# A change to a kernel

A Trainium2 kernel in raw Bass. Each change is traced through the code before it is run; then its result is given, and at the end why.

## The inputs

From the reference program:

~~~python
D_MODEL = 1024
BATCH = 1
SEQ = 512
DEPTH = 2
DEC_BATCH = 8
DEC_SEQ = 1
PAST_LEN = 4096
PAGE_SIZE = 128
D_MIX = D_MODEL
POOL_WIDTH = D_MIX // 4
POOL_WINDOWS = (2, 4, 8, 16)
POOL_GROUPS = len(POOL_WINDOWS)
POOL_GROUP_DIM = POOL_WIDTH // POOL_GROUPS
POOL_STATE = max(POOL_WINDOWS) - 1
MLSTM_WIDTH = D_MIX // 2
MLSTM_HEADS = 4
MLSTM_HEAD_DIM = MLSTM_WIDTH // MLSTM_HEADS
MLSTM_CHUNK = 128
GMLP_WIDTH = D_MIX // 4
GMLP_GROUPS = 4
GMLP_GROUP_DIM = GMLP_WIDTH // GMLP_GROUPS
GMLP_CHUNK = 128
D_IN = POOL_WIDTH + 4 * MLSTM_WIDTH + 2 * MLSTM_HEADS + 2 * GMLP_WIDTH
D_FF = 2816
N_EXPERTS = 8
TOP_K = 2
D_FF_EXPERT = 1408
PLE_DIM = 256
N_DENSE = (DEPTH + 1) // 2
N_MOE = DEPTH // 2
RMS_EPS = 1e-6
kernel_name = "hybrid_pool_mlstm_gmlp_decoder_step"
~~~

The reference program's inputs, by name, type and shape:

~~~text
x_prompt: float32 [1, 512, 1024]
x_sample: float32 [8, 1, 1024]
state_pool: float32 [2, 8, 15, 256]
state_mlstm_C: float32 [2, 8, 4, 128, 128]
state_mlstm_n: float32 [2, 8, 4, 128]
state_mlstm_m: float32 [2, 8, 4]
p_prompt: float32 [2, 1, 512, 256]
p_sample: float32 [2, 8, 1, 256]
norm_mix_pre: float32 [2, 1024]
norm_mix_post: float32 [2, 1024]
norm_ffn_pre: float32 [2, 1024]
norm_ffn_post: float32 [2, 1024]
norm_ple: float32 [2, 1024]
w_in: float32 [2, 1024, 2824]
pool_w: float32 [2, 4, 64, 64]
pool_scale: float32 [2, 256]
mlstm_b_i: float32 [2, 4]
mlstm_b_f: float32 [2, 4]
mlstm_norm_w: float32 [2, 512]
gmlp_norm_w: float32 [2, 256]
gmlp_ws: float32 [2, 4, 128, 128]
gmlp_bs: float32 [2, 4, 128]
w_out: float32 [2, 1024, 1024]
ffn_w_gate: float32 [1, 1024, 2816]
ffn_w_up: float32 [1, 1024, 2816]
ffn_w_down: float32 [1, 2816, 1024]
moe_router_w: float32 [1, 1024, 8]
moe_router_b: float32 [1, 8]
moe_w_gate: float32 [1, 8, 1024, 1408]
moe_w_up: float32 [1, 8, 1024, 1408]
moe_w_down: float32 [1, 8, 1408, 1024]
ple_w_gate: float32 [2, 1024, 1024]
ple_w_proj: float32 [2, 256, 1024]
~~~

## The kernel

This version passes the check below. Parts that the changes do not touch are left out, as marked.

~~~python
import concourse.bass as bass
from concourse import mybir
from contextlib import ExitStack
f32 = mybir.dt.float32
f32r = mybir.dt.float32r
u32 = mybir.dt.uint32
ACT = mybir.ActivationFunctionType
ALU = mybir.AluOpType
AXX = mybir.AxisListType.X
P = 128
DEPTH, DM, SEQ, NB = 2, 1024, 512, 8
TOK = SEQ + NB
HALF = TOK // 2
DC = DM // P
TT = SEQ // P
H, DH = 4, 128
NE, FS = 8, 1408
FCH = FS // P
KMAX = FCH
# ... lines 20 to 27 left out
Z_POOL, Z_Q, Z_K, Z_V, Z_O, Z_GU, Z_GV = 0, 2, 6, 10, 14, 18, 20
WIN_P, WOUT_P, GU_P, DOWN_P, PLE_P = 11, 4, 11, 4, 8
CAP = 160
CAP2 = CAP - P
# ... lines 32 to 34 left out
def win_base(L):
    return 0 if L == 0 else ple_base(0) + PLE_P
def wout_base(L):
    return win_base(L) + WIN_P
def ffn_base(L):
    return wout_base(L) + WOUT_P
def ple_base(L):
    return ffn_base(L) + SLICES[L] * (GU_P + DOWN_P)
# ... lines 43 to 47 left out
def build(nc, A, O):
    ctx = ExitStack()
    with ctx:
        def sb(name, shape, dt=f32):
            return ctx.enter_context(nc.sbuf_tensor(name, shape, dt))
        def sem(name):
            return ctx.enter_context(nc.semaphore(name))
        x = sb("x", [P, DC, TOK])
        with nc.sbuf_tensor("z_before_xg", [P, 8 * TOK], f32), \
                nc.sbuf_tensor("xg", [P, DC, 2, CAP], f32r) as xg:
            pass
        zreg = sb("zreg", [P, 23 * TOK])
# ... lines 60 to 66 left out
        ut = z[:, 17:19]
# ... lines 68 to 73 stand in the diff
                nc.sbuf_tensor("h_lo", [P, DC, TOK], f32r) as h_lo:
            pass
        ra = sb("region_a", [P, 2 * DC * TOK])
# ... lines 77 to 82 stand in the diff
        with nc.sbuf_tensor("gu_hi", [P, FCH, TOK], f32r) as gu_hi, \
                nc.sbuf_tensor("gu_lo", [P, FCH, TOK], f32r) as gu_lo:
            pass
        y_hi = sb("y_hi", [P, DC, TOK], f32r)
        y_lo = sb("y_lo", [P, DC, TOK], f32r)
        rb = sb("region_b", [P, 2 * (FCH - DC) * TOK])
        EXT = PST + SEQ
        with nc.sbuf_tensor("p_hi", [P, 2, TOK], f32r) as p_hi, \
# ... lines 91 to 105 stand in the diff
        bdw = sb("bdw", [P, 2, P])
        gate_b = sb("gate_b", [H, 2, DEPTH])
        sg_b = sb("sg_b", [P, 2, DEPTH, 2])
        bsr = sb("bsr", [4, DEPTH, P])
# ... lines 110 to 186 left out
        xslot = nc.dram_tensor("xslot", ((NE + 1) * CAP, DM), f32).ap()
# ... lines 188 to 194 stand in the diff
        x_in, c_in, w_small = sem("x_in"), sem("c_in"), sem("w_small")
# ... lines 196 to 208 left out
        m_out = sem("m_out")
# ... lines 210 to 232 left out
        yx_t, ys_ok, y_stored, cb_a, cb_b, cb_t, cb_acc = (
            sem(s) for s in ("yx_t", "ys_ok", "y_stored", "cb_a", "cb_b", "cb_t", "cb_acc"))
# ... lines 235 to 237 left out
        yt_t, yt_ev, out_st = sem("yt_t"), sem("yt_ev"), sem("out_st")
# ... lines 239 to 244 stand in the diff
        def _(sp):
            tokp = A["x_prompt"][0].rearrange("(t p) c -> p t c", p=P)
# ... lines 247 to 298 stand in the diff
                    sp.dma_start(O["y_prompt"][0, t * P:(t + 1) * P, :], y_tok[:, t % 2, :]).then_inc(y_st[t % 2], 16)
                else:
                    sp.dma_start(O["y_sample"][:, 0, :], y_tok[0:NB, t % 2, :]).then_inc(y_st[t % 2], 16)
            sp.wait_ge(y_st[0], 16 * 3)
            sp.wait_ge(y_st[1], 16 * 2)
        @block.gpsimd
        def _(pool):
            pool.dma_start(const[:, :], A["shape_constants"]).then_inc(c_in, 16)
# ... lines 307 to 348 left out
            for L in range(DEPTH):
# ... lines 350 to 378 left out
                src = 0
                for g, w in enumerate(WINDOWS):
# ... lines 381 to 386 left out
                    src = 1 - src
# ... lines 388 to 422 left out
                for h in range(H):
                    hn = H * L + h
                    for i in range(TT):
# ... lines 426 to 428 left out
                        pool.affine_select(out=E[:, i % 2, 0:P], in_=E[:, i % 2, 0:P], compare_op=ALU.is_ge, fill=0.0,
                                           base=0, pattern=[[1, P]], channel_multiplier=-1).then_inc(e_mask, 1)
# ... lines 431 to 458 left out
                if L:
# ... lines 460 to 468 left out
                    def load_slots(at):
                        pool.dma_start(xs[:, 0, :], xslot[bass.ds(at, P), :]).then_inc(xs_in, 16)
                        pool.dma_start(xs[0:CAP2, 1, :], xslot[bass.ds(at + P, CAP2), :]).then_inc(xs_in, 16)
                    load_slots(0)
                    with pool.Fori(0, NE) as e:
# ... lines 474 to 481 stand in the diff
                        if t >= 2:
                            pool.wait_ge(cb_b, t - 1)
                        for k in range(2):
                            pool.indirect_dma_start(out=yrow[0:n, t % 2, k, :], out_offset=None, in_=yslot[:, :],
# ... lines 486 to 488 left out
            pool.wait_ge(out_st, 16 * 5 * DEPTH)
            pool.wait_ge(m_out, 16 * 2 * DEPTH)
# ... lines 491 to 493 left out
        def _(pe):
# ... lines 495 to 508 left out
            def norm(N):
                for c in range(DC):
                    pe.wait_ge(sq_ready, N * DC + c + 1)
# ... lines 512 to 523 stand in the diff
                        mm(o, whk, two(rhs_hi[:, k])[:, a], st, False)
                        mm(o, whk, two(rhs_lo[:, k])[:, a], False, False)
                    for a in range(2):
# ... lines 527 to 539 stand in the diff
                pe.wait_ge(gw_lo, L + 1)
# ... lines 541 to 682 left out
                if L:
# ... lines 684 to 710 left out
                    def slots_in(e, k, first=False):
# ... lines 712 to 716 left out
                        nc.tensor.transpose(aux[:, k % 2, P:CAP], xs[0:CAP2, 1, k * P:(k + 1) * P],
                                            ident[0:CAP2, 0:CAP2]).then_inc(xg_t, 1)
                    def rows_out(e, d):
                        pe.wait_ge(pair_free[d % 2], e * (GU_P + DOWN_P) + (ffn_base(1) + GU_P + d // 2 + 1))
                        if d >= 2:
# ... lines 722 to 751 stand in the diff
                            if d:
                                rows_out(e, d - 1)
# ... lines 754 to 760 stand in the diff
                        for a in range(2):
# ... lines 762 to 770 stand in the diff
                        n = P if t < TT else NB
# ... lines 772 to 790 left out
            pe.wait_ge(ple_x, DC * DEPTH)
# ... lines 792 to 799 left out
# ... lines 800 to 829 stand in the diff
# ... lines 830 to 832 left out
            def norm(N, src, ready):
# ... lines 834 to 858 left out
            for L in range(DEPTH):
# ... lines 860 to 868 left out
                act.drain()
                nc.scalar.activation(rows[:, R_F], rows[:, R_F], ACT.Identity, bias=gate_b[:, 1, L:L + 1])
                act.drain()
                nc.scalar.activation(rows[:, R_EM], rows[:, R_F], ACT.Abs)
                act.drain()
                nc.scalar.activation(rows[:, R_EM], rows[:, R_EM], ACT.Exp, scale=-1.0)
                act.drain()
                nc.scalar.activation(rows[:, R_EM], rows[:, R_EM], ACT.Ln, bias=one[0:H]).then_inc(gate_l1, 1)
                def take_z(s, q, i):
# ... lines 878 to 884 stand in the diff
# ... lines 885 to 956 left out
                for h in range(H):
# ... lines 958 to 962 left out
# ... lines 963 to 973 stand in the diff
                    cp(p_hi[:, j, SEQ:TOK], aux[:, 3, 0:NB]).then_inc(p_hi_ok, 1)
                act.wait_ge(pair_free[0], ffn_base(L))
                act.wait_ge(pair_free[1], ffn_base(L))
# ... lines 977 to 979 left out
                if L:
                    act.wait_ge(rt_max, 1)
                    nc.scalar.activation(gwt[:, :, 1], gwt[:, :, 1], ACT.Sigmoid).then_inc(rt_e, 1)
                    act.wait_ge(rt_t, 1)
                    cp(grow[:, 0:SEQ], aux[0:NE, 3, :])
                    act.drain()
                    cp(grow[:, SEQ:TOK], aux[0:NE, 2, 0:NB]).then_inc(rt_row, 1)
# ... lines 987 to 993 stand in the diff
                                act.wait_ge(pe_slab, q * 2 + 1)
                                if slots:
                                    act.wait_ge(pair_free[0], q + 1)
                                    ins = nc.scalar.activation(sg[:, 0:CAP], sg[:, 0:CAP], ACT.Silu)
                                else:
                                    ins = nc.scalar.activation(two(sg), lin[:, 0:2, 0:HALF], ACT.Silu)
                                ins.then_inc(silu_ok, 1)
                            else:
                                act.wait_ge(pair_free[1], q + 1)
                                if slots:
                                    ins = cp(gs[:, bass.ds(i, 1), 0].rearrange("p a t -> p (a t)"), gt[:, 0:CAP])
# ... lines 1005 to 1014 stand in the diff
                        rows_b(e, DC - 1)
                    def rows_b(e, d):
# ... lines 1017 to 1034 stand in the diff
                        if t >= 2:
# ... lines 1036 to 1038 left out
                else:
                    for e in range(SLICES[0]):
                        b = ffn_base(0) + e * (GU_P + DOWN_P)
                        def take_gu0(s, q, i):
                            if s == 0:
                                act.wait_ge(pe_slab, q * 2 + 1)
                                nc.scalar.activation(two(sg), lin[:, 0:2, 0:HALF], ACT.Silu).then_inc(pair_free[0], 1)
# ... lines 1046 to 1053 stand in the diff
                norm(5 * L + 4, x, (x_upd, DC * (2 * L + 1)))
                round_h(3 * L + 2)
                def take_ple(s, q, i):
                    if s == 0:
                        act.wait_ge(pe_slab, q * 2 + 1)
# ... lines 1059 to 1065 stand in the diff
                if t >= 2:
# ... lines 1067 to 1069 left out
        def _(dve):
            def tt(out, a, b, op):
# ... lines 1072 to 1090 stand in the diff
                def scaled(c):
                    stt(ht[:, c % 2], x[:, c], cols[:, w + c:w + c + 1], rn, ALU.mult, ALU.mult).then_inc(ht_ready, 1)
                scaled(0)
                for c in range(DC):
# ... lines 1095 to 1102 left out
                    tt(h_lo[:, c], ht[:, c % 2], h_hi[:, c].bitcast(f32), ALU.subtract).then_inc(h_ready, 1)
# ... lines 1104 to 1108 left out
            def add_rows(t):
                n = P if t < TT else NB
                dve.wait_ge(cb_t, t + 1)
# ... lines 1112 to 1118 stand in the diff
                dve.wait_ge(gw_ok, L + 1)
# ... lines 1120 to 1126 stand in the diff
                tt(rows[:, R_M, SEQ:TOK], tsm[:, :], rows[:, R_IG, SEQ:TOK], ALU.max).then_inc(gate_scan, 1)
                dve.wait_ge(pool_win, L + 1)
                dve.wait_ge(pool_t, L + 1)
                for g, w in enumerate(WINDOWS):
# ... lines 1131 to 1133 left out
                dve.drain()
# ... lines 1135 to 1173 left out
                for h in range(H):
# ... lines 1175 to 1184 left out
                    tt(D[:, h, 0:SEQ], D[:, h, 0:SEQ], aux[:, 3, :], ALU.max).then_inc(nd_max, 1)
# ... lines 1186 to 1192 left out
                dve.wait_ge(y_hi_ok, L + 1)
# ... lines 1194 to 1200 stand in the diff
                    tt(p_lo[:, j, SEQ:TOK], aux[:, 3, 0:NB], p_hi[:, j, SEQ:TOK].bitcast(f32), ALU.subtract).then_inc(p_ok, 1)
# ... lines 1202 to 1205 left out
                if L == 0:
                    nc.vector.tensor_copy(rwh[:, :, :], rwf[:, :, :])
                    dve.drain()
                    tt(rwl[:, :, :], rwf[:, :, :], rwh[:, :, :].bitcast(f32), ALU.subtract).then_inc(rw_lo, 1)
# ... lines 1210 to 1261 left out
                if L:
                    def both(out, s):
                        return nc.vector.tensor_reduce(out, lin[:, 2 * s, 0:2 * CAP].rearrange("p (a t) -> p t a", a=2),
                                                       AXX, ALU.add)
# ... lines 1266 to 1272 stand in the diff
                                if slots:
                                    dve.wait_ge(pe_slab, q * 2 + 1)
                                    both(sg[:, 0:CAP], 0).then_inc(pair_free[0], 1)
                                return
                            dve.wait_ge(pe_slab, q * 2 + 2)
                            if slots:
                                both(gt[:, CAP:2 * CAP], 1)
                                dve.drain()
                            dve.wait_ge(silu_ok, e * GU_P + (i + 1))
                            if slots:
                                tt(gt[:, 0:CAP], sg[:, 0:CAP], gt[:, CAP:2 * CAP], ALU.mult).then_inc(pair_free[1], 1)
# ... lines 1284 to 1289 stand in the diff
                                src, hi, lo = gt, gu_hi[:, bass.ds(i, 1)], gu_lo[:, bass.ds(i, 1)]
# ... lines 1291 to 1300 stand in the diff
                                if d >= 2:
                                    dve.wait_ge(yx_t, e * DC + (d - 1))
                                both(ytb[:, s], s).then_inc(pair_free[s], 1)
                            else:
# ... lines 1305 to 1317 stand in the diff
                        stt(ctok[0:n, t % 2, :], yrow[0:n, t % 2, 1, :], gwt[0:n, t, 1:2], ctok[0:n, t % 2, :], ALU.mult, ALU.add).then_inc(cb_b, 1)
# ... lines 1319 to 1321 left out
                else:
                    for e in range(SLICES[0]):
                        b = ffn_base(0) + e * (GU_P + DOWN_P)
                        def take_gu0(s, q, i):
                            if s == 0:
# ... lines 1327 to 1332 stand in the diff
                               gu_hi[:, bass.ds(i, 1)].rearrange("p a t -> p (a t)").bitcast(f32), ALU.subtract).then_inc(gu_ok, 1)
                        def take_down0(s, q, i):
# ... lines 1335 to 1342 stand in the diff
                make_h(3 * L + 2, 64 + 8 * L)
                def take_ple(s, q, i):
                    if s == 0:
# ... lines 1346 to 1356 stand in the diff
        "ffn_w_up", "ffn_w_down", "moe_router_w", "moe_router_b", "moe_w_gate", "moe_w_up", "moe_w_down",
        "ple_w_gate", "ple_w_proj"]
_OUTS = [("y_prompt", (1, SEQ, DM)), ("y_sample", (NB, 1, DM)),
         ("new_pool_prompt", (DEPTH, 1, PST, 256)), ("new_C_prompt", (DEPTH, 1, H, DH, DH)),
# ... lines 1361 to 1364 left out
def kernel(**inputs):
# ... lines 1366 to 1376 left out
    for g, w in enumerate(WINDOWS):
        rows, j = slice(64 * (g % 2), 64 * (g % 2) + 64), g // 2
# ... lines 1379 to 1381 left out
    arrays, A, O = {}, {}, {}
    for name in _INS + ["shape_constants"]:
        a = np.ascontiguousarray(const if name == "shape_constants" else inputs[name])
        arrays[f"in_{name}"] = a
        A[name] = nc.dram_tensor(f"in_{name}", a.shape, mb.dt.from_np(a.dtype), kind="ExternalInput").ap()
    for name, shape in _OUTS:
        O[name] = nc.dram_tensor(f"out_{name}", shape, mb.dt.float32, kind="ExternalOutput").ap()
# ... lines 1389 to 1391 left out
~~~

## The check

Each version is built for the chip and then run in the instruction-level simulator with its race detector on. The run must end, and the outputs must be finite and agree with the reference within bounds. A version can fail by a data race, a semaphore race, a deadlock, NaN or inf, wrong values, a read of memory that it has not written, or a refusal by the build. The simulator fills memory that was never written with NaN and refuses most reads of bytes that still belong to an earlier tile.

## Change 1, to the kernel above

~~~diff
--- before.py
+++ after.py
@@ -68,6 +68,7 @@
         p_tok = zreg[:, 19 * TOK:19 * TOK + 5 * PLE].rearrange("p (t c) -> p t c", c=PLE)
         gb = z[:, 22]
         xs = zreg[:, 17 * TOK:17 * TOK + 2 * DM].rearrange("p (a c) -> p a c", c=DM)
+        ys0 = zreg[:, 8 * TOK + 2 * DC * CAP:8 * TOK + 2 * DC * CAP + DM]
         x_tok = zreg[:, 0:5 * DM].rearrange("p (t c) -> p t c", c=DM)
         y_tok = zreg[:, 0:2 * DM].rearrange("p (t c) -> p t c", c=DM)
         with nc.sbuf_tensor("h_hi", [P, DC, TOK], f32r) as h_hi, \
@@ -77,6 +78,8 @@
         with nc.sbuf_tensor("gs", [P, FCH, 2, CAP], f32r) as gs:
             pass
         with nc.sbuf_tensor("htok", [P, 5, DM], f32) as htok:
+            pass
+        with nc.sbuf_tensor("rows", [H, 6, TOK], f32) as rows:
             pass
         with nc.sbuf_tensor("yrow", [P, 2, 2, DM], f32) as yrow, nc.sbuf_tensor("ctok", [P, 2, DM], f32) as ctok:
             pass
@@ -91,15 +94,16 @@
                 nc.sbuf_tensor("p_lo", [P, 2, TOK], f32r) as p_lo:
             pass
         rc = sb("region_c", [P, 2, 2, EXT])
-        wst = sb("wst", [P, 2, KMAX * P])
-        whi = sb("whi", [P, 2, KMAX * P], f32r)
-        wlo = sb("wlo", [P, 2, KMAX * P], f32r)
-        with nc.sbuf_tensor("ys", [P, 2, DM], f32) as ys, nc.sbuf_tensor("ytb", [P, 2, CAP], f32) as ytb:
+        with nc.sbuf_tensor("wlo", [P, 4, KMAX * P], f32r) as wlo:
             pass
-        rows = sb("rows", [H, 6, TOK])
+        wst = sb("wst", [P, 4, KMAX * P])
+        whi = sb("whi", [P, 4, KMAX * P], f32r)
+        ytb = sb("ytb", [P, 2, CAP])
         const = sb("const", [P, NCONST])
         cols = sb("cols", [P, 96])
         colrows = ra[0:96, 0:P]
+        with nc.sbuf_tensor("ys1", [P, DM], f32) as ys1:
+            pass
         gwf = sb("gwf", [P, DC * GW + 92])
         gwh = sb("gwh", [P, DC * GW + 92], f32r)
         gwl = sb("gwl", [P, DC * GW + 92], f32r)
@@ -188,7 +192,7 @@
         yslot = nc.dram_tensor("yslot", (NSLOT + 1, DM), f32).ap()
         lin = ctx.enter_context(nc.psum_tensor("lin", [P, 4, 512], f32))
         aux = ctx.enter_context(nc.psum_tensor("aux", [P, 4, 512], f32))
-        staged = [sem("staged0"), sem("staged1")]
+        staged = [sem(f"staged{n}") for n in range(4)]
         hi_done, lo_done = sem("hi_done"), sem("lo_done")
         pe_slab = sem("pe_slab")
         pair_free = [sem("pair_free0"), sem("pair_free1")]
@@ -239,6 +243,25 @@
         y_st = [sem("y_st0"), sem("y_st1")]
         ctx.enter_context(nc.allow_non_contiguous_dma(reason="per-head rows and state columns are a few words each"))
         block = ctx.enter_context(nc.Block())
+        def pair_loop(eng, base, pairs, par, body):
+            turns = (pairs - 1) // 2
+            if isinstance(base, int) and base == 0:
+                body(0, 0, 0)
+                body(1, 1, 1)
+                first = 1
+            else:
+                first = 0
+            if turns - first > 1:
+                with eng.Fori(first, turns) as j:
+                    for a in range(2):
+                        body(j * 2 + (base + a), j * 2 + a, (par + a) % 2)
+                done = 2 * turns
+            else:
+                done = 2 * first
+            for i in range(done, pairs):
+                body(base + i, i, (par + i) % 2)
+        def expert_par(a):
+            return (ffn_base(1) + a * (GU_P + DOWN_P)) % 2
         def kcs(phase):
             return {"win": (8, 8), "wout": (8, 8), "gu": (8, 8), "down": (11, 11), "ple": (8, 2)}[phase]
         @block.sync
@@ -247,52 +270,46 @@
             for t in range(TT):
                 sp.dma_start(x_tok[:, t, :], tokp[:, t, :]).then_inc(x_in, 16)
             sp.dma_start(x_tok[0:NB, TT, :], A["x_sample"][:, 0, :]).then_inc(x_in, 16)
-            def load(q, s, src, kc, n):
-                if not (isinstance(q, int) and q == 0):
-                    sp.wait_ge(hi_done, q * 2 + (s - 1))
-                    sp.wait_ge(lo_done, q * 2 + (s - 1))
-                sp.dma_start(wst[:, s, 0:kc * n].rearrange("p (k n) -> p k n", n=n), src).then_inc(staged[s], 16)
+            def load(q, par, s, src, kc):
+                slot = 2 * par + s
+                if not (isinstance(q, int) and q < 2):
+                    sp.wait_ge(pe_slab, q * 2 + (s - 3))
+                sp.dma_start(wst[:, slot, 0:kc * P].rearrange("p (k n) -> p k n", n=P), src).then_inc(staged[slot], 16)
             def cut(w, c):
                 return w.rearrange("(k p) n -> p k n", p=P)[:, :, bass.ds(c, P)]
+            def loads(base, pairs, par, srcs, kc):
+                def body(q, i, par):
+                    for s in range(2):
+                        load(q, par, s, srcs(s, i), kc[s])
+                pair_loop(sp, base, pairs, par, body)
             for L in range(DEPTH):
-                w_in = A["w_in"][L]
-                b = win_base(L)
-                if L == 0:
-                    for s in range(2):
-                        load(0, s, cut(w_in, s * P), DC, P)
-                with sp.Fori(1 if L == 0 else 0, Z_GU // 2) as i:
-                    for s in range(2):
-                        load(i + b, s, cut(w_in, i * 2 * P + s * P), DC, P)
-                for i in range(Z_GU // 2, WIN_P):
-                    for s in range(2):
-                        load(i + b, s, cut(w_in, (2 * i + s) * P + 2 * H), DC, P)
-                with sp.Fori(0, WOUT_P) as i:
-                    for s in range(2):
-                        load(i + wout_base(L), s, cut(A["w_out"][L], i * 2 * P + s * P), DC, P)
+                b, n_low = win_base(L), Z_GU // 2
+                loads(b, n_low, b % 2, lambda s, i: cut(A["w_in"][L], i * 2 * P + s * P), kcs("win"))
+                loads(b + n_low, WIN_P - n_low, (b + n_low) % 2,
+                      lambda s, i: cut(A["w_in"][L], i * 2 * P + (s * P + Z_GU * P + 2 * H)), kcs("win"))
+                b = wout_base(L)
+                loads(b, WOUT_P, b % 2, lambda s, i: cut(A["w_out"][L], i * 2 * P + s * P), kcs("wout"))
                 if L == 0:
                     for e in range(SLICES[0]):
-                        with sp.Fori(0, GU_P) as i:
-                            for s, w in enumerate(("ffn_w_gate", "ffn_w_up")):
-                                load(i + ffn_base(0) + e * (GU_P + DOWN_P), s, cut(A[w][0], i * P + e * FS), DC, P)
-                        with sp.Fori(0, DOWN_P) as i:
-                            for s in range(2):
-                                load(i + ffn_base(0) + e * (GU_P + DOWN_P) + GU_P, s,
-                                     cut(A["ffn_w_down"][0, e * FS:(e + 1) * FS], i * 2 * P + s * P), FCH, P)
+                        b = ffn_base(0) + e * (GU_P + DOWN_P)
+                        loads(b, GU_P, b % 2,
+                              lambda s, i: cut(A[("ffn_w_gate", "ffn_w_up")[s]][0], i * P + e * FS), kcs("gu"))
+                        loads(b + GU_P, DOWN_P, (b + GU_P) % 2,
+                              lambda s, i: cut(A["ffn_w_down"][0, e * FS:(e + 1) * FS], i * 2 * P + s * P), kcs("down"))
                 else:
-                    with sp.Fori(0, NE) as e:
-                        def expert(w):
-                            return A[w][0][bass.ds(e, 1)].rearrange("a (k p) n -> p (a k) n", p=P)
-                        with sp.Fori(0, GU_P) as i:
-                            for s, w in enumerate(("moe_w_gate", "moe_w_up")):
-                                load(i + (e * (GU_P + DOWN_P) + ffn_base(1)), s,
-                                     expert(w)[:, :, bass.ds(i * P, P)], DC, P)
-                        with sp.Fori(0, DOWN_P) as i:
-                            for s in range(2):
-                                load(i + (e * (GU_P + DOWN_P) + (ffn_base(1) + GU_P)), s,
-                                     expert("moe_w_down")[:, :, bass.ds(i * 2 * P + s * P, P)], FCH, P)
-                with sp.Fori(0, PLE_P) as i:
-                    load(i + ple_base(L), 0, cut(A["ple_w_gate"][L], i * P), DC, P)
-                    load(i + ple_base(L), 1, cut(A["ple_w_proj"][L], i * P), 2, P)
+                    def expert(e, par):
+                        def w(name):
+                            return A[name][0][bass.ds(e, 1)].rearrange("a (k p) n -> p (a k) n", p=P)
+                        b = e * (GU_P + DOWN_P) + ffn_base(1)
+                        loads(b, GU_P, par,
+                              lambda s, i: w(("moe_w_gate", "moe_w_up")[s])[:, :, bass.ds(i * P, P)], kcs("gu"))
+                        loads(b + GU_P, DOWN_P, (par + GU_P) % 2,
+                              lambda s, i: w("moe_w_down")[:, :, bass.ds(i * 2 * P + s * P, P)], kcs("down"))
+                    with sp.Fori(0, NE // 2) as j:
+                        for a in range(2):
+                            expert(j * 2 + a, expert_par(a))
+                b = ple_base(L)
+                loads(b, PLE_P, b % 2, lambda s, i: cut(A[("ple_w_gate", "ple_w_proj")[s]][L], i * P), kcs("ple"))
             for t in range(TT + 1):
                 sp.wait_ge(yt_ev, t + 1)
                 if t < TT:
@@ -474,8 +491,8 @@
                         pool.wait_ge(xg_t, e * DC + DC)
                         load_slots(e * CAP + CAP)
                         pool.wait_ge(ys_ok, e * DC + DC)
-                        pool.dma_start(yslot[bass.ds(e * CAP, P), :], ys[:, 0, :]).then_inc(y_stored, 16)
-                        pool.dma_start(yslot[bass.ds(e * CAP + P, CAP2), :], ys[0:CAP2, 1, :]).then_inc(y_stored, 16)
+                        pool.dma_start(yslot[bass.ds(e * CAP, P), :], ys0).then_inc(y_stored, 16)
+                        pool.dma_start(yslot[bass.ds(e * CAP + P, CAP2), :], ys1[0:CAP2, :]).then_inc(y_stored, 16)
                     pool.wait_ge(y_stored, 32 * (NE + 1))
                     for t in range(5):
                         n = P if t < TT else NB
@@ -512,12 +529,13 @@
                     for a in range(2):
                         last = mm(aux[:, a, 0:HALF], bcol(C_MEAN), two(sq[:, c % 4])[:, a], c == 0, c == DC - 1)
                     last.then_inc(sq_used, 1)
-            def slab(q, s, kc, rhs_hi, rhs_lo):
+            def slab(q, par, s, kc, rhs_hi, rhs_lo):
+                w = 2 * par + s
                 pe.wait_ge(lo_done, q * 2 + (s + 1))
                 if not (isinstance(q, int) and q == 0):
                     pe.wait_ge(pair_free[s], q)
                 for k in range(kc):
-                    whk, wlk = whi[:, s, k * P:(k + 1) * P], wlo[:, s, k * P:(k + 1) * P]
+                    whk, wlk = whi[:, w, k * P:(k + 1) * P], wlo[:, w, k * P:(k + 1) * P]
                     st, en = k == 0, k == kc - 1
                     for a in range(2):
                         o = lin[:, 2 * s + a, 0:HALF]
@@ -527,13 +545,10 @@
                         last = mm(lin[:, 2 * s + a, 0:HALF], wlk, two(rhs_hi[:, k])[:, a], False, en)
                 last.then_inc(pe_slab, 1)
             def stream(base, pairs, kc, rhs):
-                first = 1 if isinstance(base, int) and base == 0 else 0
-                for q in range(first):
+                def body(q, i, par):
                     for s in range(2):
-                        slab(0, s, kc[s], *rhs[s])
-                with pe.Fori(first, pairs) as i:
-                    for s in range(2):
-                        slab(i + base, s, kc[s], *rhs[s])
+                        slab(q, par, s, kc[s], *rhs[s])
+                pair_loop(pe, base, pairs, base % 2, body)
             hh, yy, gg, pp = (h_hi, h_lo), (y_hi, y_lo), (gu_hi, gu_lo), (p_hi, p_lo)
             for L in range(DEPTH):
                 norm(5 * L)
@@ -722,30 +737,32 @@
                             pe.wait_ge(ys_ok, e * DC + (d - 1))
                         nc.tensor.transpose(aux[:, 2 + d % 2, 0:P], ytb[:, d % 2, 0:P], ident)
                         nc.tensor.transpose(aux[0:CAP2, 2 + d % 2, P:2 * P], ytb[:, d % 2, P:CAP], ident).then_inc(yx_t, 1)
-                    def slab_slots(q, s, kc, rhs):
+                    def slab_slots(q, par, s, kc, rhs):
+                        w = 2 * par + s
                         pe.wait_ge(lo_done, q * 2 + (s + 1))
                         pe.wait_ge(pair_free[s], q)
                         for k in range(kc):
-                            whk, wlk = whi[:, s, k * P:(k + 1) * P], wlo[:, s, k * P:(k + 1) * P]
+                            whk, wlk = whi[:, w, k * P:(k + 1) * P], wlo[:, w, k * P:(k + 1) * P]
                             hl = rhs[:, k].rearrange("p a t -> p (a t)")
                             mm(lin[:, 2 * s, 0:2 * CAP], whk, hl, k == 0, False)
                             last = mm(lin[:, 2 * s, 0:NMIN], wlk, hl[:, 0:NMIN], False, k == kc - 1)
                         last.then_inc(pe_slab, 1)
-                    def expert(e, slots):
+                    def expert(e, a, par, slots):
                         b = e * (GU_P + DOWN_P) + ffn_base(1)
-                        with pe.Fori(0, GU_P) as i:
+                        def gu(q, i, par):
                             for s in range(2):
                                 if slots:
-                                    slab_slots(i + b, s, DC, xg)
+                                    slab_slots(q, par, s, DC, xg)
                                 else:
-                                    slab(i + b, s, DC, h_hi, h_lo)
+                                    slab(q, par, s, DC, h_hi, h_lo)
+                        pair_loop(pe, b, GU_P, par, gu)
                         pe.wait_ge(gu_ok, e * GU_P + GU_P * (SLICES[0] + 1))
                         for d in range(DC):
-                            q = b + (GU_P + d // 2)
+                            q, dpar = b + (GU_P + d // 2), (par + GU_P + d // 2) % 2
                             if slots:
-                                slab_slots(q, d % 2, FCH, gs)
+                                slab_slots(q, dpar, d % 2, FCH, gs)
                             else:
-                                slab(q, d % 2, FCH, gu_hi, gu_lo)
+                                slab(q, dpar, d % 2, FCH, gu_hi, gu_lo)
                             if d == 0:
                                 pe.wait_ge(gb_ok, e + 1)
                             slots_in(e + 1, d)
@@ -754,7 +771,7 @@
                         rows_out(e, DC - 1)
                     for k in range(DC):
                         slots_in(0, k)
-                    with pe.Fori(0, NE) as e:
+                    def run(e, a, par):
                         fit = pe.value_load(fitu[0:1, bass.ds(e, 1)], min_val=0, max_val=1)
                         pe.wait_ge(xg_ok, e * DC + DC)
                         pe.wait_ge(pk, e + 1)
@@ -762,9 +779,12 @@
                             last = mm(aux[:, a, 0:HALF], pick_e[:, :], two(grow[:, :])[:, a])
                         last.then_inc(gb_mm, 1)
                         with pe.If(fit == 1):
-                            expert(e, True)
+                            expert(e, a, par, True)
                         with pe.Else():
-                            expert(e, False)
+                            expert(e, a, par, False)
+                    with pe.Fori(0, NE // 2) as j:
+                        for a in range(2):
+                            run(j * 2 + a, a, expert_par(a))
                     pe.wait_ge(pair_free[0], ple_base(1))
                     pe.wait_ge(pair_free[1], ple_base(1))
                     for t in range(5):
@@ -800,30 +820,26 @@
         def _(act):
             def cp(out, in_, **k):
                 return nc.scalar.activation(out, in_, ACT.Copy, **k)
-            def split(q, s, kc):
-                act.wait_ge(staged[s], q * 16 + 16)
-                if not (isinstance(q, int) and q == 0):
-                    act.wait_ge(pe_slab, q * 2 + (s - 1))
-                cp(whi[:, s, 0:kc * P], wst[:, s, 0:kc * P]).then_inc(hi_done, 1)
-            def stream(base, pairs, kc, after, take, table=None):
+            def split(q, par, s, kc):
+                slot = 2 * par + s
+                act.wait_ge(staged[slot], (q + (2 - par)) * 8)
+                cp(whi[:, slot, 0:kc * P], wst[:, slot, 0:kc * P]).then_inc(hi_done, 1)
+            def stream(base, pairs, kc, after, take, table=None, par=None):
                 if table is not None:
                     nc.scalar.activation(spare[:, :], epsc[:, :], table)
-                def pair(q, i, nxt):
-                    split(q, 1, kc[1])
-                    take(0, q, i)
-                    if nxt:
-                        split(q + 1, 0, nxt)
-                    take(1, q, i)
-                first = 1 if isinstance(base, int) and base == 0 else 0
-                if first:
-                    pair(0, 0, kc[0])
-                with act.Fori(first, pairs - 1) as i:
-                    pair(i + base, i, kc[0])
-                pair(base + pairs - 1, pairs - 1, after)
+                par = base % 2 if par is None else par
+                def pair(q, i, par, nxt):
+                    for s in range(2):
+                        if nxt and nxt[s]:
+                            split(q + 1, 1 - par, s, nxt[s])
+                        take(s, q, i)
+                pair_loop(act, base, pairs - 1, par, lambda q, i, par: pair(q, i, par, kc))
+                pair(base + (pairs - 1), pairs - 1, (par + pairs - 1) % 2, after)
             act.wait_ge(setup_pool, 1)
             act.wait_ge(cols_t, 1)
             cp(cols[:, :], aux[:, 3, 0:96]).then_inc(cols_ok, 1)
-            split(0, 0, DC)
+            for s in range(2):
+                split(0, 0, s, DC)
             for c in range(DC):
                 act.wait_ge(x_t, c + 1)
                 cp(x[:, c, 0:SEQ], aux[:, c % 3, :]).then_inc(x_ok, 1)
@@ -878,7 +894,7 @@
                     act.wait_ge(pe_slab, q * 2 + (s + 1))
                     cp(z[:, bass.ds(i * 2 + s, 1)].rearrange("p a (b c) -> p (a b) c", c=HALF),
                        lin[:, 2 * s:2 * s + 2, 0:HALF]).then_inc(pair_free[s], 1)
-                stream(win_base(L), WIN_P, kcs("win"), kcs("wout")[0], take_z)
+                stream(win_base(L), WIN_P, kcs("win"), kcs("wout"), take_z)
                 act.wait_ge(pair_free[0], wout_base(L))
                 act.wait_ge(pair_free[1], wout_base(L))
                 nc.scalar.activation(z[:, Z_O:Z_O + H], z[:, Z_O:Z_O + H], ACT.Sigmoid).then_inc(sig_o, 1)
@@ -963,11 +979,12 @@
                     rsqrt(hs2[:, 0:TOK], hs1[:, 0:TOK], False).then_inc(hr, 1)
                 act.wait_ge(hy2, H * (L + 1))
                 act.wait_ge(g_y, L + 1)
+                act.wait_ge(m_out, 32 * (L + 1))
                 cp(y_hi[:, 0:2], z[:, Z_POOL:Z_POOL + 2])
                 cp(y_hi[:, 2:6], z[:, Z_O:Z_O + H])
                 cp(y_hi[:, 6:8], z[:, Z_GU:Z_GU + 2]).then_inc(y_hi_ok, 1)
                 act.wait_ge(y_ok, L + 1)
-                stream(wout_base(L), WOUT_P, kcs("wout"), kcs("gu")[0], take_z)
+                stream(wout_base(L), WOUT_P, kcs("wout"), (DC, 0 if L else DC), take_z)
                 for j in range(2):
                     act.wait_ge(p_t, 2 * L + j + 1)
                     cp(p_hi[:, j, 0:SEQ], aux[:, 2, :])
@@ -987,7 +1004,7 @@
                     def slots_hi(e, k):
                         act.wait_ge(xg_t, e * DC + (k + 1))
                         cp(xg[:, k, 0], aux[:, k % 2, 0:CAP]).then_inc(xg_hi, 1)
-                    def expert(e, slots):
+                    def expert(e, a, par, slots):
                         b = e * (GU_P + DOWN_P) + ffn_base(1)
                         def take_gu(s, q, i):
                             if s == 0:
@@ -1005,10 +1022,11 @@
                                 else:
                                     ins = cp(gu_hi[:, bass.ds(i, 1)].rearrange("p a t -> p (a t)"), gt)
                                 ins.then_inc(gu_hi_ok, 1)
-                        stream(b, GU_P, kcs("gu"), FCH, take_gu, ACT.Silu)
+                        stream(b, GU_P, kcs("gu"), kcs("down"), take_gu, ACT.Silu, par)
                         for d in range(DC):
                             q, s = b + (GU_P + d // 2), d % 2
-                            split(q + s, 1 - s, FCH if d < DC - 1 else DC)
+                            if d < DC - 1 or a == 0:
+                                split(q + 1, (par + GU_P + d // 2 + 1) % 2, s, FCH if d < DC - 2 else DC)
                             slots_hi(e + 1, d)
                             if d:
                                 rows_b(e, d - 1)
@@ -1017,18 +1035,24 @@
                         if d == 0:
                             act.wait_ge(y_stored, e * 32 + 32)
                         act.wait_ge(yx_t, e * DC + (d + 1))
-                        cp(ys[:, :, d * P:(d + 1) * P],
-                           aux[:, 2 + d % 2, 0:2 * P].rearrange("p (a c) -> p a c", c=P)).then_inc(ys_ok, 1)
+                        cp(ys0[:, d * P:(d + 1) * P], aux[:, 2 + d % 2, 0:P])
+                        cp(ys1[0:CAP2, d * P:(d + 1) * P], aux[0:CAP2, 2 + d % 2, P:2 * P]).then_inc(ys_ok, 1)
                     for k in range(DC):
                         slots_hi(0, k)
-                    with act.Fori(0, NE) as e:
+                    def run(e, a, par):
                         fit = act.value_load(fitu[0:1, bass.ds(e, 1)], min_val=0, max_val=1)
                         act.wait_ge(gb_mm, e + 1)
                         cp(two(gb), aux[:, 0:2, 0:HALF]).then_inc(gb_ok, 1)
                         with act.If(fit == 1):
-                            expert(e, True)
+                            expert(e, a, par, True)
                         with act.Else():
-                            expert(e, False)
+                            expert(e, a, par, False)
+                    with act.Fori(0, NE // 2) as j:
+                        for a in range(2):
+                            if a == 0:
+                                split(j * 2 * (GU_P + DOWN_P) + ffn_base(1), expert_par(0), 1, DC)
+                            run(j * 2 + a, a, expert_par(a))
+                    split(ple_base(1), ple_base(1) % 2, 1, kcs("ple")[1])
                     for t in range(5):
                         n = P if t < TT else NB
                         act.wait_ge(y_back[t % 2], 32 * (t // 2 + 1))
@@ -1046,8 +1070,8 @@
                             else:
                                 act.wait_ge(pair_free[1], q + 1)
                                 cp(gu_hi[:, bass.ds(i, 1)].rearrange("p a t -> p (a t)"), gt).then_inc(gu_hi_ok, 1)
-                        stream(b, GU_P, kcs("gu"), kcs("down")[0], take_gu0, ACT.Silu)
-                        stream(b + GU_P, DOWN_P, kcs("down"), DC, lambda s, q, i: None)
+                        stream(b, GU_P, kcs("gu"), kcs("down"), take_gu0, ACT.Silu)
+                        stream(b + GU_P, DOWN_P, kcs("down"), kcs("gu") if e == 0 else kcs("ple"), lambda s, q, i: None)
                 act.wait_ge(pair_free[0], ple_base(L))
                 act.wait_ge(pair_free[1], ple_base(L))
                 norm(5 * L + 3, acc, None)
@@ -1059,7 +1083,7 @@
                         if not (isinstance(i, int) and i == 0):
                             act.wait_ge(pair_free[1], q)
                         nc.scalar.activation(two(sg), lin[:, 0:2, 0:HALF], ACT.Sigmoid).then_inc(pair_free[0], 1)
-                stream(ple_base(L), PLE_P, kcs("ple"), kcs("win")[0] if L < DEPTH - 1 else 0, take_ple, ACT.Sigmoid)
+                stream(ple_base(L), PLE_P, kcs("ple"), kcs("win") if L < DEPTH - 1 else None, take_ple, ACT.Sigmoid)
             for t in range(TT + 1):
                 n = P if t < TT else NB
                 act.wait_ge(yt_t, t + 1)
@@ -1072,19 +1096,20 @@
                 return nc.vector.tensor_tensor(out, a, b, op)
             def stt(out, a, s, b, op0, op1):
                 return nc.vector.scalar_tensor_tensor(out=out, in0=a, scalar=s, in1=b, op0=op0, op1=op1)
-            def split(q, s, kc):
+            def split(q, par, s, kc):
+                slot = 2 * par + s
                 dve.wait_ge(hi_done, q * 2 + (s + 1))
-                tt(wlo[:, s, 0:kc * P], wst[:, s, 0:kc * P], whi[:, s, 0:kc * P].bitcast(f32), ALU.subtract).then_inc(lo_done, 1)
-            def stream(base, pairs, kc, after, take):
-                def pair(q, i, nxt):
-                    split(q, 1, kc[1])
-                    take(0, q, i)
-                    if nxt:
-                        split(q + 1, 0, nxt)
-                    take(1, q, i)
-                with dve.Fori(0, pairs - 1) as i:
-                    pair(i + base, i, kc[0])
-                pair(base + pairs - 1, pairs - 1, after)
+                tt(wlo[:, slot, 0:kc * P], wst[:, slot, 0:kc * P], whi[:, slot, 0:kc * P].bitcast(f32),
+                   ALU.subtract).then_inc(lo_done, 1)
+            def stream(base, pairs, kc, after, take, par=None):
+                par = base % 2 if par is None else par
+                def pair(q, i, par, nxt):
+                    for s in range(2):
+                        if nxt and nxt[s]:
+                            split(q + 1, 1 - par, s, nxt[s])
+                        take(s, q, i)
+                pair_loop(dve, base, pairs - 1, par, lambda q, i, par: pair(q, i, par, kc))
+                pair(base + (pairs - 1), pairs - 1, (par + pairs - 1) % 2, after)
             def nothing(s, q, i):
                 pass
             def make_h(N, w, rows_too=False):
@@ -1112,7 +1137,8 @@
                 o = acc[:, :, t * P:t * P + n].rearrange("p (a c) t -> p a c t", a=2)
                 i = lin[:, 2 * (t % 2):2 * (t % 2) + 2, :].rearrange("p a (c t) -> p a c t", t=P)[:, :, :, 0:n]
                 tt(o, o, i, ALU.add).then_inc(cb_acc, 1)
-            split(0, 0, DC)
+            for s in range(2):
+                split(0, 0, s, DC)
             dve.wait_ge(cols_ok, 1)
             dve.wait_ge(x_ok, DC + 1)
             for L in range(DEPTH):
@@ -1120,7 +1146,7 @@
                 tt(gwl[:, :], gwf[:, :], gwh[:, :].bitcast(f32), ALU.subtract).then_inc(gw_lo, 1)
                 dve.wait_ge(r_ready, 5 * L + 1)
                 make_h(3 * L, 8 * L)
-                stream(win_base(L), WIN_P, kcs("win"), kcs("wout")[0], nothing)
+                stream(win_base(L), WIN_P, kcs("win"), kcs("wout"), nothing)
                 dve.wait_ge(gate_lf, L + 1)
                 nc.vector.tensor_tensor_scan(rows[:, R_G, 0:SEQ], rows[:, R_F, 0:SEQ], rows[:, R_A, 0:SEQ], 0.0, ALU.add, ALU.add)
                 nc.vector.tensor_tensor_scan(rows[:, R_M, 0:SEQ], rows[:, R_F, 0:SEQ], rows[:, R_IG, 0:SEQ], 0.0, ALU.add, ALU.max)
@@ -1194,7 +1220,7 @@
                 tt(y_lo[:, 0:2], z[:, Z_POOL:Z_POOL + 2], y_hi[:, 0:2].bitcast(f32), ALU.subtract)
                 tt(y_lo[:, 2:6], z[:, Z_O:Z_O + H], y_hi[:, 2:6].bitcast(f32), ALU.subtract)
                 tt(y_lo[:, 6:8], z[:, Z_GU:Z_GU + 2], y_hi[:, 6:8].bitcast(f32), ALU.subtract).then_inc(y_ok, 1)
-                stream(wout_base(L), WOUT_P, kcs("wout"), kcs("gu")[0], nothing)
+                stream(wout_base(L), WOUT_P, kcs("wout"), (DC, 0 if L else DC), nothing)
                 for j in range(2):
                     dve.wait_ge(p_hi_ok, 2 * L + j + 1)
                     tt(p_lo[:, j, 0:SEQ], aux[:, 2, :], p_hi[:, j, 0:SEQ].bitcast(f32), ALU.subtract)
@@ -1266,7 +1292,7 @@
                     def slots_lo(e, k):
                         dve.wait_ge(xg_hi, e * DC + (k + 1))
                         tt(xg[:, k, 1], aux[:, k % 2, 0:CAP], xg[:, k, 0].bitcast(f32), ALU.subtract).then_inc(xg_ok, 1)
-                    def expert(e, slots):
+                    def expert(e, a, par, slots):
                         b = e * (GU_P + DOWN_P) + ffn_base(1)
                         def take_gu(s, q, i):
                             if s == 0:
@@ -1284,6 +1310,7 @@
                                 src, hi, lo = gt[:, 0:CAP], gs[:, bass.ds(i, 1), 0], gs[:, bass.ds(i, 1), 1]
                             else:
                                 dve.wait_ge(gb_ok, e + 1)
+                                dve.drain()
                                 tt(two(gt), two(sg), lin[:, 2:4, 0:HALF], ALU.mult).then_inc(pair_free[0], 1)
                                 dve.drain()
                                 tt(gt, gt, gb, ALU.mult).then_inc(pair_free[1], 1)
@@ -1291,10 +1318,11 @@
                             dve.wait_ge(gu_hi_ok, e * GU_P + (i + (GU_P * SLICES[0] + 1)))
                             tt(lo.rearrange("p a t -> p (a t)"), src, hi.rearrange("p a t -> p (a t)").bitcast(f32),
                                ALU.subtract).then_inc(gu_ok, 1)
-                        stream(b, GU_P, kcs("gu"), FCH, take_gu)
+                        stream(b, GU_P, kcs("gu"), kcs("down"), take_gu, par)
                         for d in range(DC):
                             q, s = b + (GU_P + d // 2), d % 2
-                            split(q + s, 1 - s, FCH if d < DC - 1 else DC)
+                            if d < DC - 1 or a == 0:
+                                split(q + 1, (par + GU_P + d // 2 + 1) % 2, s, FCH if d < DC - 2 else DC)
                             slots_lo(e + 1, d)
                             dve.wait_ge(pe_slab, q * 2 + (s + 1))
                             if slots:
@@ -1305,13 +1333,19 @@
                                 tt(two(acc[:, d]), two(acc[:, d]), lin[:, 2 * s:2 * s + 2, 0:HALF], ALU.add).then_inc(pair_free[s], 1)
                     for k in range(DC):
                         slots_lo(0, k)
-                    with dve.Fori(0, NE) as e:
+                    def run(e, a, par):
                         fit = dve.value_load(fitu[0:1, bass.ds(e, 1)], min_val=0, max_val=1)
                         nc.vector.tensor_copy(pick_e[:, :], ident[0:NE, bass.ds(e, 1)].to_broadcast([NE, P])).then_inc(pk, 1)
                         with dve.If(fit == 1):
-                            expert(e, True)
+                            expert(e, a, par, True)
                         with dve.Else():
-                            expert(e, False)
+                            expert(e, a, par, False)
+                    with dve.Fori(0, NE // 2) as j:
+                        for a in range(2):
+                            if a == 0:
+                                split(j * 2 * (GU_P + DOWN_P) + ffn_base(1), expert_par(0), 1, DC)
+                            run(j * 2 + a, a, expert_par(a))
+                    split(ple_base(1), ple_base(1) % 2, 1, kcs("ple")[1])
                     for t in range(5):
                         n = P if t < TT else NB
                         dve.wait_ge(cb_a, t + 1)
@@ -1327,6 +1361,7 @@
                                 return
                             dve.wait_ge(pe_slab, q * 2 + 2)
                             dve.wait_ge(pair_free[0], q + 1)
+                            dve.drain()
                             tt(two(gt), two(sg), lin[:, 2:4, 0:HALF], ALU.mult).then_inc(pair_free[1], 1)
                             dve.wait_ge(gu_hi_ok, i + (GU_P * e + 1))
                             tt(gu_lo[:, bass.ds(i, 1)].rearrange("p a t -> p (a t)"), gt,
@@ -1335,8 +1370,8 @@
                             dve.wait_ge(pe_slab, q * 2 + (s + 1))
                             o = acc[:, bass.ds(i * 2 + s, 1)].rearrange("p a (b c) -> p (a b) c", c=HALF)
                             tt(o, o, lin[:, 2 * s:2 * s + 2, 0:HALF], ALU.add).then_inc(pair_free[s], 1)
-                        stream(b, GU_P, kcs("gu"), kcs("down")[0], take_gu0)
-                        stream(b + GU_P, DOWN_P, kcs("down"), DC, take_down0)
+                        stream(b, GU_P, kcs("gu"), kcs("down"), take_gu0)
+                        stream(b + GU_P, DOWN_P, kcs("down"), kcs("gu") if e == 0 else kcs("ple"), take_down0)
                 dve.wait_ge(r_ready, 5 * L + 4)
                 normed(2 * L + 1, 48 + 8 * L)
                 dve.wait_ge(r_ready, 5 * L + 5)
@@ -1346,11 +1381,12 @@
                         return
                     dve.wait_ge(pe_slab, q * 2 + 2)
                     dve.wait_ge(pair_free[0], q + 1)
+                    dve.drain()
                     tt(two(gt), two(sg), lin[:, 2:4, 0:HALF], ALU.mult).then_inc(pair_free[1], 1)
                     dve.drain()
                     xd = x[:, bass.ds(i, 1)].rearrange("p a t -> p (a t)")
                     tt(xd, xd, gt, ALU.add).then_inc(ple_x, 1)
-                stream(ple_base(L), PLE_P, kcs("ple"), kcs("win")[0] if L < DEPTH - 1 else 0, take_ple)
+                stream(ple_base(L), PLE_P, kcs("ple"), kcs("win") if L < DEPTH - 1 else None, take_ple)
 _INS = ["x_prompt", "x_sample", "state_pool", "state_mlstm_C", "state_mlstm_n", "state_mlstm_m", "p_prompt", "p_sample",
         "norm_mix_pre", "norm_mix_post", "norm_ffn_pre", "norm_ffn_post", "norm_ple", "w_in", "pool_w", "pool_scale",
         "mlstm_b_i", "mlstm_b_f", "mlstm_norm_w", "gmlp_norm_w", "gmlp_ws", "gmlp_bs", "w_out", "ffn_w_gate",
~~~

### Trace

1. Inventory in diff order.
- `ys0` is a view of `zreg`.
- `rows` becomes an alias at the address of `y_hi`.
- `wst`/`whi` go from 2 to 4 slots. `wlo` becomes an alias at the address of `wst`.
- `ytb` gets its own space. `ys1` aliases `gwf` and what follows.
- `staged` has four semaphores. `pair_loop` and `expert_par` are new.
- SP: loads are paced by `pe_slab` alone.
- Pool: stores come from `ys0`/`ys1`.
- PE: `slab`, `slab_slots` and `expert` take a parity, and `stream` passes `base % 2` to `pair_loop`.
- ACT and DVE: both halves of pair q+1 are split during pair q. Extra splits surround the expert loop, `m_out` gains a wait, and there are three DVE drains.

2. Parities. `win_base(0)`=0, `wout_base(0)`=11, `ffn_base(0)`=15, `ple_base(0)`=45 with two slices, `win_base(1)`=53, `wout_base(1)`=64, `ffn_base(1)`=68. Eight experts of 15 pairs give `ple_base(1)`=188. Expert e=2j+a starts at 68+30j+15a, whose parity is a. `expert_par(0)`=0 and `expert_par(1)`=83%2=1, so the two agree.

3. `pair_loop` trips.
- PE win (base 0, 11 pairs): bodies 0 and 1, turns=5, Fori(1,5) covers 2..9, then 10.
- ACT/DVE win (10 pairs): 0, 1, turns=4, Fori(1,4) covers 2..7, then 8, 9, and the closing pair 10.
- SP low part (9 pairs): 0, 1, 2..7, 8; then base 9 with 2 pairs gives turns=0, both static.
- Four pairs: turns=1, all static. Expert gu on ACT: 0..7, 8, 9, then 10.
Each index occurs once, in order.

4. Staged values. ACT waits `(q + (2 - par)) * 8`: q=0 gives 16, q=1 gives 16, q=2 gives 32, q=69 (par 1) gives 560=35*16, the 35th odd pair. One load per slot is in flight, because load q waits for the slab of q-2, whose split had consumed the earlier count. The full multiple of 16 is awaited, as the Trainium skill's DMA page requires.

5. Does reuse of `wst` race, now that `lo_done` and `hi_done` waits are gone from `load`? Load (2,0) waits `pe_slab` >= 1, load (2,1) >= 2: the slabs of (0,0) and (0,1). Each slab waited `lo_done`, which follows `hi_done`. ACT's removed `pe_slab` wait for `whi` is carried by `staged[slot]`, since SP issued that DMA only after the slab's end.

6. `wlo` on `wst`. The closed `with` frees its space, then `wst` takes it with the same shape. DVE runs `wlo = wst - whi` in place at equal indices, after ACT's read of `wst` (`hi_done`). Both addresses ascend together with no offset, so no element is overwritten before being read.

7. Split order, since `hi_done`/`lo_done` count 2q+s+1. Start: (0,0),(0,1). Pair q adds (q+1,0),(q+1,1). End of wout in layer 1 adds (68,0) only; the loop head adds (68,1) at a==0. Gu's last pair adds (79,0),(79,1) with kc 11. Down d=0..5 adds (80,0)..(82,1), d=6 adds (83,0) with DC, and d=7 adds (83,1) as a==0. For e=1, d=6 adds (98,0), d=7 is skipped, and the next j adds (98,1). After e=7, (188,0) has come from d=6 and (188,1) with kc 2 follows. ACT and DVE match, and no entry is missing or doubled.

8. Deadlock? Split (q+1,s) needs a load that needs slab (q-1,s), which needs `pair_free[s]` >= q-1, from the take of q-2. That take is already past. In the down loop, split at d needs slab d-2. Before it PE needs `slots_in` d-3 and `rows_out` d-4, whose partners ACT and DVE ran by turn d-1. This closes.

9. PE `run(e, a, par)` contains `for a in range(2): last = mm(aux[:, a, ...` and so overwrites `a` with 1. PE's `expert` never reads `a`; it uses only `par`. Harmless. ACT and DVE `run` do not overwrite it.

10. `ys0`: `xg` starts at word 4160 and holds 2560 words, ending at 6720; `ys0` is 6720..7744; `xs` starts at 8840; `gb` is at 22*520. No overlap with these. The views on lines 60 to 66 are left out. Stores are fenced by `y_stored` at `d == 0`, and the second copy carries `ys_ok` on ACT's FIFO queue.

11. `ys1`: 4096 bytes on partitions 0..31 over `gwf` and what follows. These hold mixer weights, and layer 1's mixer ends before the experts; only PLE follows. With GW=8 `gwf`, `gwh`, `gwl`, `bdw`, `gate_b`, `sg_b` and `bsr` sum to 1872+1024+16+32+1024=3968 bytes, so a little may reach the tensor of line 110, which is left out along with GW. Undecidable from the printed lines.

12. `rows`: 12480 bytes inside `y_hi` (16640). Layer 1 writes it after ACT waited `pair_free` >= `ple_base(0)`, so gu readers of layer 0 are done. Before `y_hi`, ACT waits `hy2`, `g_y` and now `m_out` >= 32*(L+1); the final Pool wait `16 * 2 * DEPTH` confirms two DMAs a layer. Could that wait hang? Only if the store depended on `y_hi`; its issue line is left out. `htok`, `gs`, `yrow` come later in layer 1.

13. Space: weights +11264, `ytb` +1280, `rows` -12480, net +64 bytes. The full total cannot be formed.

14. Take order on `sg`/`gt`: ACT rewrites `sg` for q+1 after `pair_free[1]` >= q+1; DVE rewrites `gt` after `gu_hi_ok`. The drains only add order. `take_ple` keeps its `pair_free[1]` wait, because i=0 there is a loop value.

15. Forecast: no printed line yields a fault. The riskiest new access is ACT's write of `y_hi` over `rows`, closed by `act.wait_ge(m_out, 32 * (L + 1))` together with `hy2`. The residual risk is `ys1`'s tail and unseen `zreg` views. A pass is expected.

Verdict before the run: it passes the check (chance of passing: 77 in 100).

### Result

The version passed the check.

## Why change 1 passed

A near version read memory that it had not written, or went out of bounds:

~~~text
RuntimeError: Attempt to read data for sbuf tensor wst (id: 27) accessed memory that's potentially conflicting with
  - wlo (line 97, 
~~~

From that version to this one (the hunks that bear on the fault; 5 others are left out):

~~~diff
--- before.py
+++ after.py
@@ -831,5 +831,5 @@
                 def pair(q, i, par, nxt):
                     for s in range(2):
-                        if nxt:
+                        if nxt and nxt[s]:
                             split(q + 1, 1 - par, s, nxt[s])
                         take(s, q, i)
@@ -985,5 +985,5 @@
                 cp(y_hi[:, 6:8], z[:, Z_GU:Z_GU + 2]).then_inc(y_hi_ok, 1)
                 act.wait_ge(y_ok, L + 1)
-                stream(wout_base(L), WOUT_P, kcs("wout"), kcs("gu"), take_z)
+                stream(wout_base(L), WOUT_P, kcs("wout"), (DC, 0 if L else DC), take_z)
                 for j in range(2):
                     act.wait_ge(p_t, 2 * L + j + 1)
@@ -1026,5 +1026,6 @@
                         for d in range(DC):
                             q, s = b + (GU_P + d // 2), d % 2
-                            split(q + 1, (par + GU_P + d // 2 + 1) % 2, s, FCH if d < DC - 2 else DC)
+                            if d < DC - 1 or a == 0:
+                                split(q + 1, (par + GU_P + d // 2 + 1) % 2, s, FCH if d < DC - 2 else DC)
                             slots_hi(e + 1, d)
                             if d:
@@ -1039,15 +1040,18 @@
                     for k in range(DC):
                         slots_hi(0, k)
-                    def run(e, par):
+                    def run(e, a, par):
                         fit = act.value_load(fitu[0:1, bass.ds(e, 1)], min_val=0, max_val=1)
                         act.wait_ge(gb_mm, e + 1)
                         cp(two(gb), aux[:, 0:2, 0:HALF]).then_inc(gb_ok, 1)
                         with act.If(fit == 1):
-                            expert(e, par, True)
+                            expert(e, a, par, True)
                         with act.Else():
-                            expert(e, par, False)
+                            expert(e, a, par, False)
                     with act.Fori(0, NE // 2) as j:
                         for a in range(2):
-                            run(j * 2 + a, expert_par(a))
+                            if a == 0:
+                                split(j * 2 * (GU_P + DOWN_P) + ffn_base(1), expert_par(0), 1, DC)
+                            run(j * 2 + a, a, expert_par(a))
+                    split(ple_base(1), ple_base(1) % 2, 1, kcs("ple")[1])
                     for t in range(5):
                         n = P if t < TT else NB
@@ -1102,5 +1106,5 @@
                 def pair(q, i, par, nxt):
                     for s in range(2):
-                        if nxt:
+                        if nxt and nxt[s]:
                             split(q + 1, 1 - par, s, nxt[s])
                         take(s, q, i)
@@ -1217,5 +1221,5 @@
                 tt(y_lo[:, 2:6], z[:, Z_O:Z_O + H], y_hi[:, 2:6].bitcast(f32), ALU.subtract)
                 tt(y_lo[:, 6:8], z[:, Z_GU:Z_GU + 2], y_hi[:, 6:8].bitcast(f32), ALU.subtract).then_inc(y_ok, 1)
-                stream(wout_base(L), WOUT_P, kcs("wout"), kcs("gu"), nothing)
+                stream(wout_base(L), WOUT_P, kcs("wout"), (DC, 0 if L else DC), nothing)
                 for j in range(2):
                     dve.wait_ge(p_hi_ok, 2 * L + j + 1)
@@ -1318,5 +1322,6 @@
                         for d in range(DC):
                             q, s = b + (GU_P + d // 2), d % 2
-                            split(q + 1, (par + GU_P + d // 2 + 1) % 2, s, FCH if d < DC - 2 else DC)
+                            if d < DC - 1 or a == 0:
+                                split(q + 1, (par + GU_P + d // 2 + 1) % 2, s, FCH if d < DC - 2 else DC)
                             slots_lo(e + 1, d)
                             dve.wait_ge(pe_slab, q * 2 + (s + 1))
@@ -1329,14 +1334,17 @@
                     for k in range(DC):
                         slots_lo(0, k)
-                    def run(e, par):
+                    def run(e, a, par):
                         fit = dve.value_load(fitu[0:1, bass.ds(e, 1)], min_val=0, max_val=1)
                         nc.vector.tensor_copy(pick_e[:, :], ident[0:NE, bass.ds(e, 1)].to_broadcast([NE, P])).then_inc(pk, 1)
                         with dve.If(fit == 1):
-                            expert(e, par, True)
+                            expert(e, a, par, True)
                         with dve.Else():
-                            expert(e, par, False)
+                            expert(e, a, par, False)
                     with dve.Fori(0, NE // 2) as j:
                         for a in range(2):
-                            run(j * 2 + a, expert_par(a))
+                            if a == 0:
+                                split(j * 2 * (GU_P + DOWN_P) + ffn_base(1), expert_par(0), 1, DC)
+                            run(j * 2 + a, a, expert_par(a))
+                    split(ple_base(1), ple_base(1) % 2, 1, kcs("ple")[1])
                     for t in range(5):
                         n = P if t < TT else NB
~~~

The fragile place is `wlo` laid over `wst`: once DVE's split has run, a slot holds low parts until a load overwrites it. A split may therefore read only the columns its own load wrote. Widths change between phases, and `kcs` gives PLE `(8, 2)`: its half 1 load writes 2*128 = 256 columns.

In the near version the down loop ran `split(q + 1, ..., s, FCH if d < DC - 2 else DC)` for every d and expert. At e=7, d=7 that is pair 188, half 1, slot 1, with width DC: 1024 columns. The upper 768 still held `wlo` of pair 186. The message reports exactly this kind of read, of `wst` over `wlo`. It does not name the instruction; ACT's `cp` into `whi` is the likely first one.

This version skips that split when a is 1. It issues half 1 at the loop head with DC for an expert, and after the loop with `kcs("ple")[1]`. `(DC, 0 if L else DC)` with `nxt[s]` keeps layer 1's wout from splitting (68,1) twice. The deciding rule is the message's refusal of bytes last owned by another tensor; the widths come from the code. PE multiplies only 2 chunks there, so the surplus would go unused; on a chip, not run. The earlier kernel split half 1 inside `pair` with `kc[1]`, into a separate `wlo`.

The trace in hindsight. The forecast was right. Step 7 decided most: it listed every split once, including (188,1) with kc 2, and its counts recompute: 68+11=79, e=7 ends at pair 187. It used the list for semaphore order only. Step 6 tested the in-place subtraction but never compared a split's width with its load's width, so the real risk, 256 columns loaded against 1024 read, stayed unstated, and step 15 named `y_hi` over `rows` instead. Step 11 assumed GW=8 and, like step 10 on `zreg` views and step 12 on the store's issue line, rested on left-out lines. The pass settles in the simulator that neither the tail of `ys1` nor the `m_out` wait breaks the run.

To carry over. When a prefetch is moved across a phase boundary and its staging buffer is shared with another tensor, compare the width of each read-ahead with what the load for that same pair and half wrote, at the last loop trip above all.
